# A change to a kernel

A Trainium2 kernel in Tile. Each change is traced through the code before it is run; then its result is given, and at the end why.

## The inputs

From the reference program:

~~~python
D_MODEL = 1024
BATCH = 1
SEQ = 128
DEPTH = 2
DEC_BATCH = 1
DEC_SEQ = 256
PAST_LEN = 128
GRID_W = 64
D_CONV = D_MODEL // 2
CONV_WIDTH = 31
HEAD_DIM = 64
N_HEADS_NA = D_MODEL // 128
D_NA = N_HEADS_NA * HEAD_DIM
WIN_H_MAX = 8
WIN_W = 16
QB_W = 16
KB_W = 2 * WIN_W
ROPE_BASE = 10000.0
Q_BLOCK = 128
D_GM = D_MODEL // 2
GM_CHUNK = 128
GM_GROUPS = 4
GM_CH = D_GM // GM_GROUPS
N_BRANCH = 3
D_IN = 2 * D_CONV + 3 * D_NA + 2 * D_GM + N_BRANCH * D_MODEL
N_EGROUPS = 4
EXP_PER_GROUP = 8
N_EXPERTS = N_EGROUPS * EXP_PER_GROUP
TOP_K = 2
D_EXPERT = D_MODEL // 8
ALPHA = (2 * DEPTH) ** 0.25
BETA = (8 * DEPTH) ** -0.25
LN_EPS = 1e-5
NEG_INF = -1e30
kernel_name = "hybrid_diffusion_conv_natten_gmlp_hmoe_step"
~~~

The reference program's inputs, by name, type and shape:

~~~text
x_prompt: float32 [1, 128, 1024]
x_sample: float32 [1, 256, 1024]
cache_na_k: float32 [1, 2, 128, 8, 64]
cache_na_v: float32 [1, 2, 128, 8, 64]
c: float32 [1, 1024]
c_ctx: float32 [1024]
w_ada: float32 [2, 1024, 6144]
b_ada: float32 [2, 6144]
w_in: float32 [2, 1024, 6656]
conv_dw: float32 [2, 31, 512]
conv_b: float32 [2, 512]
conv_ln_g: float32 [2, 512]
conv_ln_b: float32 [2, 512]
conv_pw: float32 [2, 512, 1024]
na_rpb: float32 [2, 8, 15, 31]
na_out: float32 [2, 512, 1024]
gm_ln_g: float32 [2, 512]
gm_ln_b: float32 [2, 512]
gm_ws: float32 [2, 4, 128, 128]
gm_bs: float32 [2, 4, 128]
gm_out: float32 [2, 512, 1024]
w_o: float32 [2, 1024, 1024]
ln1_g: float32 [2, 1024]
ln1_b: float32 [2, 1024]
rg_w: float32 [2, 1024, 4]
rg_b: float32 [2, 4]
re_w: float32 [2, 4, 1024, 8]
re_b: float32 [2, 4, 8]
moe_w1: float32 [2, 32, 1024, 128]
moe_w3: float32 [2, 32, 1024, 128]
moe_w2: float32 [2, 32, 128, 1024]
ln2_g: float32 [2, 1024]
ln2_b: float32 [2, 1024]
~~~

## The kernel

This version passes the check below. Parts that the changes do not touch are left out, as marked.

~~~python
import math
from contextlib import ExitStack
import numpy as np
import concourse.bass as bass
import concourse.tile as tile
from concourse import mybir
F32 = mybir.dt.float32
F32R = mybir.dt.float32r
BF16 = mybir.dt.bfloat16
I32 = mybir.dt.int32
U32 = mybir.dt.uint32
AF = mybir.ActivationFunctionType
# ... lines 13 to 16 left out
L = 2
D = 1024
NP, NS, T = 128, 256, 384
NT = 3
# ... lines 21 to 23 left out
NQUAD = 8
NHALF = 16
# ... lines 26 to 33 left out
C_ID, C_ONE, C_COS, C_SIN, C_I256, C_TOK, C_I32, C_I4, C_Q, C_Z = 0, 128, 256, 512, 768, 1024, 1032, 1064, 1068, 1100
NCONST = 1101
Q_DW, Q_CB, Q_CG, Q_CBB, Q_RW, Q_RB = 0, 124, 128, 132, 136, 456
NPAR = 496
def make_consts():
# ... lines 39 to 54 left out
    c[:, C_I32:C_I32 + 32] = np.arange(32)[None]
# ... lines 56 to 63 left out
class Kern:
    def __init__(self, ctx, tc, a):
# ... lines 66 to 70 left out
        self.w2_ins = {}
        self.hT_ins = {}
        self.h_ins = {}
    def bank(self, tag, bufs=2):
        return self.psum.tile([128, 512], F32, tag=tag, name="ps_" + tag, bufs=bufs)
    def mm3(self, out, whi, wlo, xhi, xlo, first, last):
        mm = self.nc.tensor.matmul
        mm(out, whi, xhi, start=first, stop=False)
        mm(out, whi, xlo, start=False, stop=False)
        mm(out, wlo, xhi, start=False, stop=last)
    def act(self, out, in_, f, **k):
        return self.nc.scalar.activation(out, in_, f, **k)
    def split(self, hi, lo, x, scale=1.0, eng=None):
        self.act(hi, x, AF.Copy, scale=scale)
        if self.late is not None:
# ... lines 86 to 90 left out
    def rstd(self, out, var):
# ... lines 92 to 94 left out
        self.rstd_ins = nc.gpsimd.tensor_tensor(out, t, self.mhalf, op=ALU.pow).ins
    def step_side(self):
        for g in list(self.side):
            try:
                next(g)
            except StopIteration:
                self.side.remove(g)
    def setup(self):
# ... lines 103 to 106 left out
        self.rawp = P("rawp", bufs=6)
        self.hp = P("hp", bufs=3)
        self.wrp = P("wrp", bufs=3)
# ... lines 110 to 116 left out
        self.con = self.cp.tile([128, NCONST], F32, name="con")
        self.first_dma(self.con[:, 0:C_ONE], a["con"][:, 0:C_ONE])
# ... lines 119 to 123 left out
        c = self.con
# ... lines 125 to 136 left out
        self.m_d = [self.dp.tile([2, 2, 2048], F32, name=f"m_d{l}") for l in range(L)]
    def setup2(self):
        nc, a = self.nc, self.a
        self.first_dma(self.con[:, C_ONE:], a["con"][:, C_ONE:])
# ... lines 141 to 149 left out
    def ada0(self, q):
        nc = self.nc
        ps = self.bank("ms")
# ... lines 153 to 160 left out
    def ada0_end(self, q):
        nc, ps = self.nc, self.adaps
        sb = self.mix.tile([128, 128], F32, tag="tmp", name="adasb", bufs=3)
        self.act(sb, ps[:, 0:128], AF.Copy)
        p2 = self.bank("ms")
        nc.tensor.transpose(p2[:, 0:128], sb, self.ident)
        mT = self.mT[0]
        nc.vector.tensor_tensor(
            mT[:, 0:16, :].rearrange("p (h q r) s -> p q h r s", h=2, r=2)[:, q],
            p2[:, 0:128].rearrange("p (h r x) -> p h r x", h=2, r=2)[:, :, :, 0:2],
            self.bT[:, 0, 0:16].rearrange("p (h q r) -> p q h r", h=2, r=2)[:, q].unsqueeze(3).to_broadcast([128, 2, 2, 2]),
            op=ALU.add)
    def ada(self, l, g):
        nc, a = self.nc, self.a
        ps = self.bank("ms")
        for kp in range(4):
# ... lines 177 to 183 left out
            yield
        sb = self.mix.tile([128, 512], F32, tag="tmp", name="adasb", bufs=3)
        self.act(sb, ps, AF.Copy)
        yield
        p2 = self.bank("ms")
# ... lines 189 to 191 left out
        nc.vector.tensor_tensor(
# ... lines 193 to 195 left out
            .unsqueeze(3).to_broadcast([128, 4, 4, 2]),
# ... lines 197 to 200 left out
        if g > 0:
# ... lines 202 to 206 left out
            for t in range(4):
                nc.gpsimd.dma_start(self.m_d[l][g - 1, :, t * 512:(t + 1) * 512], sb[32 * t:32 * t + 2, :])
        yield
    def fold_ln(self, sc, sh, par, q, name):
        nc = self.nc
        g = par[:, 8 * q:8 * q + 8].unsqueeze(2).to_broadcast([128, 8, 2])
        b = par[:, 8 * q + 8:8 * q + 16].unsqueeze(2).to_broadcast([128, 8, 2])
        o = self.sm.tile([128, 2, 8, 2], F32, tag=name, name=name, bufs=1)
        nc.vector.tensor_tensor(o[:, 0], sc, g, op=ALU.mult)
        nc.vector.tensor_tensor(o[:, 1], sc, b, op=ALU.mult)
        nc.vector.tensor_tensor(o[:, 1], o[:, 1], sh, op=ALU.add)
        return o[:, 0], o[:, 1]
    def run(self, gen):
# ... lines 220 to 225 stand in the diff
            ada = [("a", l, g, kp) for g in (1, 2) for kp in range(4)]
            if l + 1 < L:
                ada += [("a", l + 1, 0, kp) for kp in range(4)]
            for n in range(NPIECE // 4):
# ... lines 230 to 234 left out
                if n >= 1 and ada:
                    o.append(ada.pop(0))
            o += [("e", l, j) for j in range(NHALF)]
        self.order = [(*k, h) for k in o for h in range(2)]
        self.pos = {k: i for i, k in enumerate(self.order)}
        self.loaded = {}
# ... lines 241 to 247 stand in the diff
            if self.chain is not None:
                es.enter_context(self.tc.issue_after(self.chain.ins))
            self.chain = self.nc.sync.dma_start(out, in_)
    def load_first(self):
        a = self.a
        while self.first_loads:
# ... lines 254 to 257 left out
            else:
                h = int(self.first_loads[0][2]) if kind == "a" else n % 4 // 2
                k = ("a", 0, 0, n, h) if kind == "a" else ("w", 0, n // 4, h)
                if k not in self.loaded:
                    if self.nload - self.ndone >= self.NRAW:
                        return
                    self.loaded[k] = self.rawp.tile([128, 2048], F32, tag="raw", name="w_raw")
                    self.nload += 1
                c = slice(0, 2048) if kind == "a" else slice(n % 2 * 1024, (n % 2 + 1) * 1024)
                src = a["wada"][n, h] if kind == "a" else a["wst"][n // 4, h]
                self.first_dma(self.loaded[k][:, c], src[:, c])
            self.first_loads.pop(0)
    def load_to(self, n):
        if self.first_loads:
            return
        while self.nload < min(n, self.limit):
            k = self.order[self.nload]
            if k[0] == "e" and k[2] % 5 >= 3:
                w = self.wx.tile([128, 2048], F32, tag="wx", name="w_x")
            else:
                w = self.rawp.tile([128, 2048], F32, tag="raw", name="w_raw")
# ... lines 279 to 289 stand in the diff
        if j < NHALF and ("2", l, j) not in self.loaded:
            if j % 4 == 3:
                w2 = self.rp.tile([128, 2048], F32, tag="w2", name="w2")
            else:
                w2 = self.wrp.tile([128, 2048], F32, tag="wr", name="w2")
            self.w2_ins[l, j] = self.nc.sync.dma_start(w2, self.a["w2"][l * NHALF + j])
            self.loaded["2", l, j] = w2
    def get(self, k):
        self.load_to(self.pos[k] + 1)
        return self.loaded[k]
# ... lines 300 to 306 stand in the diff
        raw = self.get(("w", l, n // 4, n % 4 // 2))[:, (n % 2) * 1024:(n % 2 + 1) * 1024]
        if l == 0 and 3 <= n < 6:
            w = [self.B.tile([128, 1024], F32R, tag="B", name="wr0") for _ in range(2)]
        elif n >= NPIECE - 2:
            w = self.wx.tile([128, 2, 1024], F32R, tag="wx", name="w_l")
            w = [w[:, 0, :], w[:, 1, :]]
        else:
            w = self.wrp.tile([128, 2, 1024], F32R, tag="wr", name="wr")
            w = [w[:, 0, :], w[:, 1, :]]
        if l > 0 and n < 3:
            with self.tc.issue_after((self.x2_ins, self.h_ins[3], self.h_ins[6])[n].ins):
# ... lines 318 to 321 left out
        if n % 2 == 1:
            if self.late is not None:
# ... lines 324 to 335 left out
    def make_hT(self, l, x, q=None):
# ... lines 337 to 346 left out
        for d in range(8) if q is None else (2 * q, 2 * q + 1):
            ps = self.bank("ms" if l == 0 else ("sc", "tp")[d % 2])
# ... lines 349 to 358 left out
    def start(self, x):
        nc, mT = self.nc, self.mT[0]
        acc = [self.bank(t) for t in ("mm", "mm", "sc", "sc", "tp", "tp")]
# ... lines 362 to 369 left out
        def high(q):
            for d in (2 * q, 2 * q + 1):
                ps = self.bank("ms")
# ... lines 373 to 378 left out
        def low(q):
            for d in (2 * q, 2 * q + 1):
                nc.vector.tensor_tensor(self.hlo[:, d, :], hs.pop(d), self.hhi[:, d, :].bitcast(F32), op=ALU.subtract)
        def warm(n):
            zero = self.mix.tile([128, 512], F32, tag="tmp", name="zero", bufs=3)
            nc.vector.memset(zero, 0.0)
            for _ in range(n):
# ... lines 386 to 390 left out
        def low_part(n):
            for f in late.pop(n):
# ... lines 393 to 395 left out
        with self.tc.manual_schedule(engines={e.engine for e in (nc.tensor, nc.scalar, nc.vector)}):
# ... lines 397 to 399 left out
    def mm_ws(self, w, nk, ndb, rhi, rlo):
        wv = [z.rearrange("p (k c) -> p k c", k=nk) for z in w]
        out = []
        for b in range(ndb):
            ps = self.bank("mm")
# ... lines 405 to 409 left out
    def mm_ts(self, w, kh, ps, xhi, xlo, tiles=range(NT)):
        wv = [z.rearrange("p (k c) -> p k c", k=4) for z in w]
        for i in tiles:
            o = ps[i][:, 0:256]
            for k in range(4):
                kk = kh * 4 + k
                st, en = kh == 0 and k == 0, kh == 1 and k == 3
                mm = self.nc.tensor.matmul
                s = slice(i * 128, (i + 1) * 128)
                mm(o, xhi[:, kk, s], wv[0][:, k, :], start=st, stop=False)
                mm(o, xhi[:, kk, s], wv[1][:, k, :], start=False, stop=False)
                mm(o, xlo[:, kk, s], wv[0][:, k, :], start=False, stop=en)
    def conv(self, l):
# ... lines 423 to 425 left out
        for d in range(4):
            acc = self.mix.tile([128, W], F32, tag="cacc", name="cacc", bufs=1)
            pad = self.pad[:, d, :]
            for j in range(KTAP):
# ... lines 430 to 434 left out
                if j % 4 == 3:
                    yield
# ... lines 437 to 439 left out
            yield
# ... lines 441 to 447 left out
        yield
        mu = self.bank("ms")
# ... lines 450 to 455 left out
        yield
        vr = self.bank("ms")
# ... lines 458 to 461 left out
        nc.gpsimd.tensor_tensor(sd, sd, self.mhalf.to_broadcast([128, NT]), op=ALU.pow)
        yield
# ... lines 464 to 466 left out
        rs = self.bank("ms")[:, :T]
        nc.tensor.matmul(rs, self.one512, dg, start=True, stop=True)
        yield
# ... lines 470 to 473 left out
        for d in range(4):
# ... lines 475 to 482 left out
            yield
        self.br_conv = (hi, lo)
    def gmlp(self, l):
# ... lines 486 to 488 left out
        nc.sync.dma_start(gw[:, 512:1024], a["bs"][l:l + 1, :].to_broadcast([128, 512]))
        gb = self.B.tile([128, 1024], F32, tag="B", name="gmgb")
        nc.sync.dma_start(gb, a["gmgb"][l:l + 1, :].to_broadcast([128, 1024]))
# ... lines 492 to 494 left out
        yield
# ... lines 496 to 502 left out
        yield
        for i in range(NT):
            nc.vector.tensor_scalar(v[:, i, :], v[:, i, :], mv[:, i, 0:1], rs[:, i:i + 1],
                                    op0=ALU.subtract, op1=ALU.mult)
            nc.gpsimd.tensor_tensor(v[:, i, :], v[:, i, :], gb[:, 0:512], op=ALU.mult)
            nc.vector.tensor_tensor(v[:, i, :], v[:, i, :], gb[:, 512:1024], op=ALU.add)
            yield
        hi = self.B.tile([128, 4, T], F32R, tag="B", name="gmhi")
        lo = self.B.tile([128, 4, T], F32R, tag="B", name="gmlo")
        for g in range(4):
            ps = self.bank("ms")
# ... lines 514 to 517 left out
            nc.vector.tensor_tensor(t.rearrange("p (n q) -> p n q", n=NT),
                                    ps[:, :T].rearrange("p (n q) -> p n q", n=NT),
                                    gw[:, 512 + g * 128:512 + (g + 1) * 128].unsqueeze(1).to_broadcast([128, NT, 128]),
# ... lines 521 to 525 left out
    def attn(self, l, j):
# ... lines 527 to 568 left out
        S = []
# ... lines 570 to 617 left out
    def mixer(self, l):
# ... lines 619 to 629 left out
        gates = {}
# ... lines 631 to 655 left out
        for n, it in enumerate(seq):
# ... lines 657 to 740 left out
            elif kind == "p":
# ... lines 742 to 749 left out
                pss = self.mm_ws(w, 4, 2, *self.cur)
# ... lines 751 to 788 left out
    def open_ln1(self, l):
# ... lines 790 to 793 left out
        self.wx = P("wx", bufs=4)
# ... lines 795 to 798 left out
        rows = self.rows = {}
        md = self.m_d[l]
        def load(name, src, pool):
            t = pool.tile([128, 1024], F32, tag=name if pool is self.lp else "row", name=name, bufs=1 if pool is self.lp else 2)
# ... lines 803 to 808 left out
        xs = [self.wx.tile([128, 2, D], F32, tag="wx", name="xs") for _ in range(2)]
        self.xs = [xs[0][:, 0], xs[0][:, 1], xs[1][:, 0]]
        src = a["x"] if l == 0 else self.x_d
        nc.sync.dma_start(xs[0], src[0:256, :].rearrange("(i p) c -> p i c", p=128))
        nc.sync.dma_start(xs[1][:, 0], src[256:T, :])
        g = load("lg", a["ln"][l * 4:l * 4 + 1, :], self.mo)
        b = load("lb", a["ln"][l * 4 + 1:l * 4 + 2, :], self.mo)
        for s in range(2):
            load(f"sc2{s}", md[1, s:s + 1, 0:1024], self.lp)
            load(f"sh2{s}", md[0, s:s + 1, 1024:2048], self.lp)
        for s in range(2):
            sc, sh = rows[f"sc2{s}"], rows[f"sh2{s}"]
# ... lines 821 to 825 left out
    def route_consts(self, l):
        nc, mo, par = self.nc, self.mo, self.par
        mT = self.mT[l]
        G, B = self.fold_ln(mT[:, 32:40, :], mT[:, 24:32, :], self.lnT[:, l, :], 0, "rf")
# ... lines 830 to 832 left out
        for s in range(2):
            tb = self.lp.tile([128, 8, 40], F32, tag="t", name="tb", bufs=2)
            nc.vector.tensor_tensor(self.rwG[:, s], rw, G[:, :, s:s + 1].to_broadcast([128, 8, 40]), op=ALU.mult)
            nc.vector.tensor_tensor(tb, rw, B[:, :, s:s + 1].to_broadcast([128, 8, 40]), op=ALU.mult)
            nc.vector.tensor_reduce(two[:, 0, s, :], self.rwG[:, s].rearrange("p k e -> p e k"), axis=AX.X, op=ALU.add)
            nc.vector.tensor_reduce(two[:, 1, s, :], tb.rearrange("p k e -> p e k"), axis=AX.X, op=ALU.add)
        ps = self.bank("ms")
        nc.tensor.matmul(ps[:, 0:160], self.one512, two.rearrange("p z s e -> p (z s e)"), start=True, stop=True)
        self.S = mo.tile([128, 2, NT, 40], F32, tag="SE", name="S")
        pv = ps[:, 0:160].rearrange("p (z s e) -> p z s e", z=2, s=2)
        for i in range(NT):
            nc.vector.tensor_scalar(self.S[:, :, i, :], pv[:, :, 1 if i == 0 else 0, :], 512.0, None, op0=ALU.mult)
        nc.vector.tensor_tensor(self.S[:, 1], self.S[:, 1], par[:, Q_RB:Q_RB + 40].unsqueeze(1).to_broadcast([128, NT, 40]),
                                op=ALU.add)
    def ln1_part(self, l, cc, ps, i, between=()):
        nc = self.nc
        cs = slice(cc * 256, (cc + 1) * 256)
        g1 = self.rows["g11" if i == 0 else "g10"]
# ... lines 851 to 858 left out
    def logit_tr(self, cc, i, ps):
        nc = self.nc
        if cc == 0 and i == 0:
            self.lg = self.bank("ms")
            self.rT = {}
            nc.tensor.matmul(self.lg[:, 0:120], self.one512, self.cT[:, 0:4, 2:32], start=True, stop=False, skip_group_check=True)
# ... lines 865 to 870 left out
    def logit_mm(self, cc, i):
        rT = self.rT.pop((cc, i))
        for k in range(2):
            self.nc.tensor.matmul(self.lg[:, i * 40:(i + 1) * 40], rT[:, k, :], self.rwG[:, 1 if i == 0 else 0, cc * 2 + k, :],
                                  start=False, stop=False, skip_group_check=True)
    def ln1_tile(self, l, i):
        nc, sm, mo = self.nc, self.sm, self.mo
        if i == 0:
            self.mv1 = sm.tile([128, NT, 2], F32, tag="mv1", name="mv1", bufs=1)
            self.rs1 = mo.tile([128, NT], F32, name="rs1")
            self.nm1 = mo.tile([128, NT], F32, name="nm1")
            self.nmean = mo.tile([128, NT], F32, name="nmean")
        nc.vector.bn_aggr(self.mv1[:, i, :], self.st1[:, i, :, :])
        self.rstd(self.rs1[:, i:i + 1], self.mv1[:, i, 1:2])
        nc.vector.tensor_scalar(self.nmean[:, i:i + 1], self.mv1[:, i, 0:1], -1.0, None, op0=ALU.mult)
    def last_col(self, l, w0, w1):
        nc, rows = self.nc, self.rows
        V, G = nc.vector, nc.gpsimd
# ... lines 889 to 891 left out
        def prod(i, h):
            if h == 0:
                ts[i] = self.bank(("sc", "tp", "mm")[i])
            self.mm_ts((w0, w1)[h], h, ts, self.mhi, self.mlo, (i,))
        def norm(i):
            self.act(t[i], self.r[:, i, :], AF.Identity, scale=self.rs1[:, i:i + 1], bias=self.nm1[:, i:i + 1])
        def nmul(i):
            G.tensor_tensor(self.nm1[:, i:i + 1], self.nmean[:, i:i + 1], self.rs1[:, i:i + 1], op=ALU.mult)
        def gain(eng, i, z=slice(0, D)):
            eng.tensor_tensor(t[i][:, z], t[i][:, z], rows["sc20"][:, z], op=ALU.mult)
        def bias(eng, i, z=slice(0, D)):
            eng.tensor_tensor(t[i][:, z], t[i][:, z], rows["sh20"][:, z], op=ALU.add)
# ... lines 904 to 907 left out
        with self.tc.manual_schedule(engines={e.engine for e in (V, G, nc.scalar, nc.tensor)}):
# ... lines 909 to 915 left out
            V.scalar_tensor_tensor(t[0], self.r[:, 0, :], self.nmean[:, 0:1], rows["sc21"], op0=ALU.add, op1=ALU.mult)
# ... lines 917 to 923 left out
            V.scalar_tensor_tensor(t[0], t[0], self.rs1[:, 0:1], rows["sh21"], op0=ALU.mult, op1=ALU.add)
# ... lines 925 to 931 left out
            self.logit = self.mo.tile([128, NT, 40], F32, name="logits")
# ... lines 933 to 951 left out
            t[2] = rows["g11"]
# ... lines 953 to 958 left out
            self.route(l, self.logit[:, :, 8:40])
            self.oh0 = self.onehot(0)
# ... lines 961 to 966 left out
    def warm(self, n):
        ps = self.bank("mm")
        for _ in range(n):
            self.nc.tensor.matmul(ps[:, 0:256], self.ident, self.con[:, 0:256], start=True, stop=True)
    def logits(self, i, step):
        V = self.nc.vector
        t = self.logit[:, i, :]
        if step == 0:
            V.scalar_tensor_tensor(t, self.S[:, 0, i, :], self.nmean[:, i:i + 1], self.lg[:, i * 40:(i + 1) * 40], op0=ALU.mult, op1=ALU.add)
        else:
            V.scalar_tensor_tensor(t, t, self.rs1[:, i:i + 1], self.S[:, 1, i, :], op0=ALU.mult, op1=ALU.add)
    def top(self, i):
        self.nc.vector.max(self.m8[:, i, :], self.logit[:, i, 0:8])
    def top_index(self, i):
        self.nc.vector.max_index(self.i8[:, i, :], self.m8[:, i, :], self.logit[:, i, 0:8])
    def route(self, l, el):
        nc, sm, mo = self.nc, self.sm, self.mo
        S = lambda name, shape, dt=F32: mo.tile([128, *shape], dt, name=name)
        N6 = 2 * NT
        m8, i8 = self.m8, self.i8
        lpt = lambda name, shape: self.lp.tile([128, *shape], F32, name=name)
        e8, j8 = S("e8", (NT, 8)), S("j8", (NT, 8), U32)
        gi = i8[:, :, 0]
        pen = lpt("pen", (NT, 4))
        nc.vector.tensor_tensor(pen, self.con[:, C_I4:C_I4 + 4].unsqueeze(1).to_broadcast([128, NT, 4]),
                                gi.unsqueeze(2).to_broadcast([128, NT, 4]), op=ALU.not_equal)
        em = lpt("em", (NT, 32))
        nc.vector.scalar_tensor_tensor(em.rearrange("p i (g e) -> p i g e", g=4),
                                       pen.unsqueeze(3).to_broadcast([128, NT, 4, 8]), NEG,
# ... lines 996 to 1002 left out
        nc.vector.tensor_tensor(E, self.con[:, C_I32:C_I32 + NE].unsqueeze(1).unsqueeze(1).to_broadcast([128, NT, 2, NE]),
                                ei.unsqueeze(3).to_broadcast([128, NT, 2, NE]), op=ALU.is_equal)
        Eb = S("Eb", (NT, NE), BF16)
        self.Eb_ins = nc.vector.tensor_tensor(Eb, E[:, :, 0, :], E[:, :, 1, :], op=ALU.add)
        pc = self.bank("ms")
# ... lines 1008 to 1015 left out
        nc.vector.tensor_tensor(pr, pc[:, 0:96].rearrange("p (i e) -> p i e", i=NT).unsqueeze(2).to_broadcast([128, NT, 2, NE]),
                                E, op=ALU.mult)
        self.rank = rank = S("rank", (NT, 2))
        nc.vector.tensor_reduce(rank.rearrange("p i c -> p (i c)"), pr.rearrange("p i c e -> p (i c) e"), axis=AX.X, op=ALU.add)
        self.sid = sid = S("sid", (NT, 2))
        ovf = S("ovf", (NT, 2))
        self.ovf_ins = nc.vector.tensor_scalar(ovf, rank, float(CAP), BIG, op0=ALU.is_ge, op1=ALU.mult)
        nc.vector.scalar_tensor_tensor(sid, ei, float(CAP), rank, op0=ALU.mult, op1=ALU.add)
        nc.vector.tensor_tensor(sid, sid, ovf, op=ALU.add)
        self.pc, self.m8, self.e8 = pc, m8, e8
# ... lines 1026 to 1036 stand in the diff
        with self.tc.issue_after(self.evac_ins.ins):
            self.act(ex, ex, AF.Exp)
        self.act(S("dum", (1,)), ex[:, 0, 0:1], AF.Silu)
        se = S("se", (NT, 2))
        nc.vector.tensor_reduce(se[:, :, 0], ex[:, :, 0:4], axis=AX.X, op=ALU.add)
        nc.vector.tensor_reduce(se[:, :, 1], ex[:, :, 4:6], axis=AX.X, op=ALU.add)
        nc.vector.reciprocal(se, se)
        nc.vector.tensor_tensor(se[:, :, 0], se[:, :, 0], se[:, :, 1], op=ALU.mult)
        self.W = S("W", (NT, 2))
        nc.vector.tensor_tensor(self.W, ex[:, :, 4:6], se[:, :, 0:1].to_broadcast([128, NT, 2]), op=ALU.mult)
    def second(self):
# ... lines 1048 to 1053 stand in the diff
        nb = S("nb", (NQUAD, 4))
        nc.gpsimd.memset(nb, 0.0)
        V.tensor_copy(nb[:, :, 1:4], full[:, :, 0:3])
        V.tensor_tensor(nb[:, :, 2:4], nb[:, :, 2:4], full[:, :, 0:2], op=ALU.add)
        V.tensor_tensor(nb[:, :, 3:4], nb[:, :, 3:4], full[:, :, 0:1], op=ALU.add)
        tb = S("tbl", (2, NE))
        t0 = tb[:, 0].rearrange("p (q e) -> p q e", e=4)
        V.tensor_scalar(t0, nb, 2.0, BIG, op0=ALU.is_ge, op1=ALU.mult)
        V.scalar_tensor_tensor(t0, nb, float(CAP), t0, op0=ALU.mult, op1=ALU.add)
        V.scalar_tensor_tensor(tb[:, 1], tb[:, 0], float(-CAP), self.con[:, C_Q:C_Q + NE], op0=ALU.add, op1=ALU.add)
        V.tensor_scalar(tb[:, 0], tb[:, 0], float(-CAP), None, op0=ALU.add)
        E6 = self.E.rearrange("p i c e -> p (i c) e")
        pr = self.ep.tile([128, 2, N6, NE], F32, tag="ys2", name="pr2", bufs=1)
        V.tensor_tensor(pr, E6.unsqueeze(1).to_broadcast([128, 2, N6, NE]), tb.unsqueeze(2).to_broadcast([128, 2, N6, NE]), op=ALU.mult)
        self.sB = sB = S("sB", (2, N6))
        V.tensor_reduce(sB.rearrange("p z n -> p (z n)"), pr.rearrange("p z n e -> p (z n) e"), axis=AX.X, op=ALU.add)
        rank = self.rank.rearrange("p i c -> p (i c)")
        m = S("m", (2, N6))
        V.tensor_scalar(m[:, 0], rank, float(CAP), BIG, op0=ALU.is_lt, op1=ALU.mult)
        V.tensor_scalar(m[:, 1], rank, float(2 * CAP), BIG, op0=ALU.is_ge, op1=ALU.mult)
        V.tensor_tensor(m[:, 0], m[:, 0], rank, op=ALU.add)
        V.tensor_tensor(m[:, 0], m[:, 0], m[:, 1], op=ALU.add)
        V.tensor_tensor(sB, sB, m[:, 0:1].to_broadcast([128, 2, N6]), op=ALU.add)
        for J in range(2):
            V.tensor_scalar(self.sidj[:, 4 + J, :], sB[:, 1], -256.0 * J, None, op0=ALU.add)
        w = S("wh", (2, NQUAD, 4))
        for i in range(2):
            V.scalar_tensor_tensor(w[:, i], nb, float(i), full, op0=ALU.is_equal, op1=ALU.mult)
        V.tensor_tensor(w, w, self.con[:, C_I4:C_I4 + 4].unsqueeze(1).unsqueeze(1).to_broadcast([128, 2, NQUAD, 4]), op=ALU.mult)
        wi = S("wi", (NQUAD, 2))
        V.tensor_reduce(wi.rearrange("p q i -> p i q"), w, axis=AX.X, op=ALU.add)
        self.who = S("who", (NQUAD, 2), I32)
        V.tensor_copy(self.who, wi)
        V.tensor_scalar(w[:, 0], nb, 2.0, float(CAP), op0=ALU.is_ge, op1=ALU.mult)
        V.tensor_tensor(w[:, 0], w[:, 0], cnt, op=ALU.add)
        self.most = S("most", (1,), I32)
        V.tensor_reduce(self.most, w[:, 0].rearrange("p q e -> p (q e)"), axis=AX.X, op=ALU.max)
    def slots(self):
        nc, mo, ep = self.nc, self.mo, self.ep
        N6 = 2 * NT
        RO = ep.tile([128, 2, N6, 128], F32R, tag="xT", name="RO", bufs=2)
        V = ep.tile([128, N6, 3 * NE], F32R, tag="ys", name="V", bufs=2)
        rank = self.rank.rearrange("p i c -> p (i c)")
        i64 = self.con[:, C_I256:C_I256 + 64]
        nc.vector.tensor_tensor(RO[:, 0].rearrange("p n (t r) -> p n t r", t=4),
                                i64[:, 0:32].unsqueeze(1).unsqueeze(1).to_broadcast([128, N6, 4, 32]),
                                rank.unsqueeze(2).unsqueeze(3).to_broadcast([128, N6, 4, 32]), op=ALU.is_equal)
        for z in range(2):
            nc.vector.tensor_tensor(RO[:, 1].rearrange("p n (i z r) -> p n i z r", i=2, z=2)[:, :, :, z, :],
                                    i64.rearrange("p (i r) -> p i r", i=2).unsqueeze(1).to_broadcast([128, N6, 2, 32]),
                                    self.sB[:, 0].unsqueeze(2).unsqueeze(3).to_broadcast([128, N6, 2, 32]), op=ALU.is_equal)
        E6 = self.E.rearrange("p i c e -> p (i c) e")
        nc.vector.tensor_tensor(V[:, :, 0:NE], E6,
                                self.con[:, C_TOK:C_TOK + N6].unsqueeze(2).to_broadcast([128, N6, NE]), op=ALU.mult)
        EW = ep.tile([128, N6, NE], F32, tag="ys", name="EW", bufs=2)
        nc.vector.tensor_tensor(EW, E6, self.W.rearrange("p i c -> p (i c)").unsqueeze(2).to_broadcast([128, N6, NE]),
# ... lines 1110 to 1112 left out
        ps = self.bank("ms")
        for z in range(2):
            for n in range(N6):
                nc.tensor.matmul(ps[:, z * 96:z * 96 + 96], RO[:, z, n, :], V[:, n, :], start=n == 0, stop=n == N6 - 1)
        sl = mo.tile([128, 6 * NE], F32, name="sl")
        nc.vector.tensor_copy(sl, ps[:, 0:6 * NE])
        val = mo.tile([128, 2, NQUAD], F32, name="val")
        gate = self.gate = mo.tile([128, 2, NQUAD], F32, name="gate")
# ... lines 1121 to 1125 left out
        red = mo.tile([128, 3, NQUAD], F32, name="red")
# ... lines 1127 to 1129 left out
        zc = self.con[:, C_Z:C_Z + 1]
        self.tokf = tokf = mo.tile([128, 2, 3], F32, name="tokf")
        ends = val[:, :, NQUAD - 1]
# ... lines 1133 to 1138 left out
        c2 = mo.tile([128, 2, NQUAD], F32, name="c2")
        z = mo.tile([128, 2, NQUAD], F32, name="z")
# ... lines 1141 to 1143 left out
        self.dst = mo.tile([128, 2, NQUAD], I32, name="dst")
        nc.vector.tensor_tensor(val, val, z, op=ALU.add)
        nc.vector.tensor_copy(self.dst[:, 0, :], val[:, 0, :])
        nc.vector.scalar_tensor_tensor(self.dst[:, 1, :], val[:, 1, :], 2.0, zc.to_broadcast([128, NQUAD]), op0=ALU.mult, op1=ALU.add)
    def onehot(self, J):
        nc = self.nc
        iota = self.con[:, C_I256:C_I256 + 256]
        oh = self.ohp.tile([128, NT, 256], F32R, tag="oh", name="oh", bufs=1)
        sj = self.sidj[:, J, :] if J else self.sid.rearrange("p i c -> p (i c)")
# ... lines 1153 to 1155 left out
                                                         op0=ALU.is_equal, op1=ALU.add)
        if J == 0:
            self.oh0_ins = self.oh_ins
        return oh
# ... lines 1160 to 1165 stand in the diff
        def evac(xT, z, ps):
            o = xT[:, z * 2:z * 2 + 2, :].rearrange("p d t -> p (d t)")
            if z % 2 == 0:
                self.evac_ins = self.act(o, ps, AF.Copy)
            else:
                nc.vector.tensor_copy(o, ps)
        def slot_rows(J):
            tag, bufs = ("xT", 2) if J < 4 else ("xB", 1)
            return ep.tile([128, 8, 256], F32, tag=tag, name=tag, bufs=bufs)
# ... lines 1175 to 1180 stand in the diff
                    d = z * 2 + d2
                    n = 0
                    for i in range(NT):
                        for t in (self.thi, self.tlo):
                            nc.tensor.matmul(ps[:, d2 * 256:(d2 + 1) * 256], t[:, i, d * 128:(d + 1) * 128], oh[:, i, :],
# ... lines 1186 to 1192 stand in the diff
            def mm(i, t, ds, first, last):
                for d in ds:
                    nc.tensor.matmul(ps[d // 2][:, d % 2 * 256:(d % 2 + 1) * 256], t[:, i, d * 128:(d + 1) * 128], oh[:, i, :],
                                     start=first and d % 2 == 0, stop=last and d % 2 == 1, skip_group_check=True)
            for n, (i, t) in enumerate(((0, self.thi), (1, self.thi), (0, self.tlo), (1, self.tlo))):
                mm(i, t, range(8), n == 0, False)
            mm(2, self.thi, range(8), False, False)
            mm(2, self.tlo, range(8), False, True)
            for z in range(4):
                evac(xT, z, ps[z])
            return xT
        def weights(q, kq):
            return self.get(("e", l, 2 * q + kq // 2, kq % 2)).rearrange("p (e k c) -> p e k c", e=4, k=2)
        def copies(w, who, n):
            hv = ep.tile([128, 2, 512], F32, tag="hv", name="hv", bufs=2)
            for i in range(2):
                src = w[:, bass.ds(who[i], 1)].rearrange("p o k c -> p (o k c)")
                if (n + i) % 3 == 2:
                    self.act(hv[:, i, :], src, AF.Copy)
                else:
                    nc.vector.tensor_copy(hv[:, i, :], src)
            return hv
        def up_first(ps, q, kq, xT):
            w = weights(q, kq)
            for kk in range(2):
                k = 2 * kq + kk
                for e in range(4):
                    c = q % 2 * 128 + e * 32
                    nc.tensor.matmul(ps[e * 32:(e + 1) * 32, 0:256], xT[:, k, c:c + 32], w[:, e, kk, :],
                                     start=k == 0, stop=k == 7, skip_group_check=True)
        def up_second(ps, q, kq, xB, who):
            hv = copies(weights(q, kq), who, kq).rearrange("p i (k c) -> p i k c", k=2)
            for kk in range(2):
                k = 2 * kq + kk
                for t in range(4):
                    i, h = t // 2, t % 2
                    c = q % 4 * 64 + i * 32
                    nc.tensor.matmul(ps[t * 32:(t + 1) * 32, 256:384], xB[:, k, c:c + 32], hv[:, i, kk, h * 128:(h + 1) * 128],
                                     start=False, stop=k == 7, skip_group_check=True)
            self.done()
        def hidden(ps):
            pv = ps[:, 0:384].rearrange("p (h m f) -> p h m f", h=3, m=2)
# ... lines 1235 to 1240 stand in the diff
                nc.tensor.matmul(pt[h * 64:(h + 1) * 64, 128:192].rearrange("p (i r) -> p i r", i=2), hid[:, 2, :], ident4[:, :, h, :],
                                 start=True, stop=True)
            hT = ep.tile([128, 192], F32, tag="hidT", name="hidT", bufs=2)
            nc.vector.tensor_copy(hT, pt[:, 0:192])
            return hT
        def down_mm(q, hT, who, tag="sc"):
            hv = []
            for z in range(2):
                w2 = self.loaded["2", l, 2 * q + z].rearrange("p (e c) -> p e c", e=4)
                po = self.bank(tag)
                for e in range(4):
                    nc.tensor.matmul(po[e * 32:(e + 1) * 32, :], hT[:, e * 32:(e + 1) * 32], w2[:, e, :], start=True, stop=True)
                hv.append(copies(w2.unsqueeze(2), who, z))
                yield po, z
            po = self.bank(tag)
            for z in range(2):
                for t in range(4):
                    i, h = t // 2, t % 2
                    nc.tensor.matmul(po[t * 32:(t + 1) * 32, z * 256:(z + 1) * 256], hT[:, 128 + i * 32:160 + i * 32],
                                     hv[z][:, i, h * 256:(h + 1) * 256], start=True, stop=True)
            yield po, 2
        def scatter(view, rows, dst, n):
            ins = nc.gpsimd.indirect_dma_start(
                out=view, out_offset=bass.IndirectOffsetOnAxis(ap=dst, axis=0),
                in_=rows, in_offset=None, bounds_check=n - 1, oob_is_err=False)
# ... lines 1266 to 1271 stand in the diff
            for po, z in down_mm(q, hT, who):
                if z == 0:
                    self.act(yv[:, :, 0, :], po.rearrange("p (h c) -> p h c", h=2), AF.Copy, scale=self.gate[:, 0, q:q + 1])
                elif z == 1:
                    nc.vector.tensor_scalar(yv[:, :, 1, :], po.rearrange("p (h c) -> p h c", h=2), self.gate[:, 0, q:q + 1], None, op0=ALU.mult)
                    scatter(self.y_d, ys, self.dst[:, 0, q:q + 1], 2 * T)
                else:
                    y2 = ep.tile([128, 512], F32, tag="ys2", name="ys2", bufs=1)
                    self.act(y2, po, AF.Copy, scale=self.gate[:, 1, q:q + 1])
                    scatter(self.y_d.rearrange("t (h c) -> (t h) c", h=2), y2, self.dst[:, 1, q:q + 1], 4 * T)
            for z in range(2):
                self.load_w2(l, 2 * q + z + 4)
        def down_keep(q, hT, who):
            ys = ep.tile([128, 2, D], F32R, tag="xT", name="ysk", bufs=2)
            y2 = ep.tile([128, 2, 512], F32R, tag="ys", name="ysk2", bufs=2)
            yv = ys.rearrange("p n (h z c) -> p n h z c", h=2, z=2)
            for po, z in down_mm(q, hT, who):
                g = self.gate[:, z // 2, q:q + 1]
                if z < 2:
                    hi, lo, src = yv[:, 0, :, z, :], yv[:, 1, :, z, :], po.rearrange("p (h c) -> p h c", h=2)
                else:
                    hi, lo, src = y2[:, 0, :], y2[:, 1, :], po
                self.act(hi, src, AF.Copy, scale=g)
# ... lines 1295 to 1331 stand in the diff
        o12 = self.ohp.tile([128, 2, T], F32R, tag="oh", name="oT", bufs=1)
        oT = [o0, o12[:, 0, :], o12[:, 1, :]]
        for k in range(3):
            nc.vector.tensor_scalar(oT[k][:, 0:256], iota, self.tokf[:, 0, k:k + 1], None, op0=ALU.is_equal)
            nc.vector.tensor_scalar(oT[k][:, 256:T], iota[:, 0:128], self.tokf[:, 1, k:k + 1], None, op0=ALU.is_equal)
        ys, y2 = down_keep(q, hT, who[q])
        ps = [[self.bank(("tp", "mm", "sc")[i]) for z in range(2)] for i in range(NT)]
        with tc.manual_schedule(engines={nc.tensor.engine}):
            for i in range(NT):
                for z in range(2):
                    c = slice(i * 128, (i + 1) * 128)
                    for n in range(2):
                        nc.tensor.matmul(ps[i][z], oT[0][:, c], ys[:, n, z * 512:(z + 1) * 512], start=n == 0, stop=False)
                    for n in range(2):
# ... lines 1346 to 1362 stand in the diff
        with tc.If(most > 2 * CAP):
            wo = self.wrp.tile([128, 2048], F32, tag="wr", name="wo")
            part = lambda c, n: wo[:, c:c + NT * n].rearrange("p (i e) -> p i e", i=NT)
            ix, gw = part(512, NE).bitcast(I32), part(640, NE)
            ixc, gwc, ov = part(768, 4).bitcast(I32), part(780, 4), wo[:, 792:794]
            for i in range(NT):
# ... lines 1369 to 1371 left out
                tok = self.con[:, C_TOK + 2 * i:C_TOK + 2 * i + 1]
# ... lines 1373 to 1382 left out
            t01 = ep.tile([128, 2, D], F32, tag="xT", name="t01", bufs=2)
            t2 = ep.tile([128, 2, D], F32, tag="xT", name="t2", bufs=2)
            tT = [t01[:, 0, :], t01[:, 1, :], t2[:, 0, :]]
            for i in range(NT):
                t = t2[:, 1, :]
                nc.vector.tensor_tensor(t, self.thi[:, i, :].bitcast(F32), self.tlo[:, i, :].bitcast(F32), op=ALU.add)
                for d in range(8):
                    ps = self.bank("tp")
                    nc.tensor.transpose(ps[:, 0:128], t[:, d * 128:(d + 1) * 128], self.ident)
                    nc.vector.tensor_copy(tT[i][:, d * 128:(d + 1) * 128], ps[:, 0:128])
            with tc.For_i(0, NQUAD, 1) as it:
                nc.vector.tensor_copy(ixc, ix[:, :, bass.ds(it * 4, 4)])
                nc.vector.tensor_copy(gwc, gw[:, :, bass.ds(it * 4, 4)])
                w = [self.wx.tile([128, 2048], F32, tag="wx", name="w_ov") for _ in range(4)]
                for h in range(4):
                    nc.sync.dma_start(w[h], a["w13"][bass.ds(it * 2 + (l * NHALF + h // 2), 1), h % 2].rearrange("o p c -> p (o c)"))
                w2 = [self.rawp.tile([128, 2048], F32, tag="raw", name="w2_ov") for _ in range(2)]
                for z in range(2):
                    nc.sync.dma_start(w2[z], a["w2"][bass.ds(it * 2 + (l * NHALF + z), 1)].rearrange("o p c -> p (o c)"))
                for e in range(4):
                    for i in range(NT):
                        ps = self.bank("mm")
# ... lines 1405 to 1409 left out
                        hid = ep.tile([128, 2, 64], F32, tag="hid", name="hidov", bufs=1)
                        self.act(hid, pv[:, :, 0, :], AF.Silu)
                        nc.vector.tensor_tensor(hid, hid, pv[:, :, 1, :], op=ALU.mult)
                        pt = self.bank("ms")
                        nc.tensor.transpose(pt[:, 0:128], hid.rearrange("p h f -> p (h f)"), self.ident)
                        hT = wo[:, 256:384]
                        nc.vector.tensor_copy(hT, pt[:, 0:128])
                        yo = wo[:, 1024:1024 + D]
                        yv = yo.rearrange("p (h z c) -> p h z c", h=2, z=2)
                        for z in range(2):
                            po = self.bank("sc")
                            nc.tensor.matmul(po, hT, w2[z][:, e * 512:(e + 1) * 512], start=True, stop=True)
# ... lines 1422 to 1429 left out
            t = self.rawp.tile([128, 2, D], F32, tag="raw", name="yy")
            nc.sync.dma_start(t, self.y_d.rearrange("(c t) d -> t c d", c=2)[i * 128:(i + 1) * 128])
            self.yy.append(t)
    def ln2(self, l, ps):
        nc, a, sm = self.nc, self.a, self.sm
        V, G = nc.vector, nc.gpsimd
        x2 = self.hp.tile([128, NT, D], F32, tag="H", name="x2")
        last = l == L - 1
        yy, rows = self.yy, self.rows
        Z = [slice(0, 512), slice(512, 1024)]
        st = [sm.tile([128, 6], F32, tag="st2", name="st2", bufs=3) for _ in range(NT)]
# ... lines 1441 to 1447 left out
        def mul(i, z):
            V.tensor_tensor(r[i][:, Z[z]], ps[i][z], rows["g20"][:, Z[z]], op=ALU.mult)
# ... lines 1450 to 1462 left out
        def end1(i):
            V.scalar_tensor_tensor(r[i], r[i], nm[i], rows["l2g"], op0=ALU.add, op1=ALU.mult)
        def end2(i):
            for z in Z:
                V.scalar_tensor_tensor(r[i][:, z], r[i][:, z], rs[i], rows["l2b"][:, z], op0=ALU.mult, op1=ALU.add)
                out(i, z)
        with self.tc.manual_schedule(engines={e.engine for e in (V, G, nc.scalar, nc.tensor)}):
            pair(G, 0, 1)
            with self.tc.issue_after(self.lo_ins.ins):
# ... lines 1472 to 1474 left out
            V.tensor_tensor(r[0], r[0], rows["g21"], op=ALU.mult)
# ... lines 1476 to 1479 left out
            with self.tc.issue_after(self.comb_ins.ins):
# ... lines 1481 to 1496 left out
            if last:
                G.tensor_tensor(r[0], r[0], rows["l2g"], op=ALU.mult)
# ... lines 1499 to 1502 left out
                for z in (1, 0):
                    G.tensor_tensor(r[0][:, Z[z]], r[0][:, Z[z]], rows["l2b"][:, Z[z]], op=ALU.add)
# ... lines 1505 to 1511 left out
        self.load_to(self.ndone + self.NRAW)
        return x2
    def spill(self, l, x):
        nc, a = self.nc, self.a
        rows = []
        for k in (2, 3):
            t = self.B.tile([128, D], F32, tag="B", name=f"l2{k}")
            nc.sync.dma_start(t, a["ln"][l * 4 + k:l * 4 + k + 1, :].to_broadcast([128, D]))
            rows.append(t)
        with self.tc.issue_after(self.lo_ins.ins):
            for i in range(NT):
                nc.gpsimd.tensor_tensor(x[:, i, :], x[:, i, :], rows[0], op=ALU.mult)
                nc.gpsimd.tensor_tensor(x[:, i, :], x[:, i, :], rows[1], op=ALU.add)
                nc.gpsimd.dma_start(self.x_d[i * 128:(i + 1) * 128, :], x[:, i, :])
    def moe(self, l):
# ... lines 1527 to 1532 left out
        self.ep = st.enter_context(tc.tile_pool(name=f"ep{l}", bufs=1, reuse_waits="tile"))
        ps = self.experts(l)
        if l == L - 1:
            t = self.rawp.tile([128, 2, D], F32, tag="raw", name="l2")
            for k, name in enumerate(("l2g", "l2b")):
                self.rows[name] = t[:, k, :]
                nc.sync.dma_start(t[:, k, :], a["ln"][l * 4 + 2 + k:l * 4 + 3 + k, :].to_broadcast([128, D]))
        else:
            self.limit = self.pos["w", l + 1, 0, 1] + 1
            self.load_to(self.limit)
# ... lines 1543 to 1564 left out
def layout(inp):
# ... lines 1566 to 1571 left out
    o["con"], o["tri"] = make_consts()
# ... lines 1573 to 1690 left out
~~~

## The check

Each version is built for the chip and then run in the instruction-level simulator with its race detector on. The run must end, and the outputs must be finite and agree with the reference within bounds. A version can fail by a data race, a semaphore race, a deadlock, NaN or inf, wrong values, a read of memory that it has not written, or a refusal by the build. The simulator fills memory that was never written with NaN and refuses most reads of bytes that still belong to an earlier tile. Tile gives a tile its slot at its first write; tiles of one tag take their slots in the order in which the code first writes them, while other ready work may be reordered; a deadlock over slots is found when the kernel is built.

## Change 1, to the kernel above

~~~diff
--- before.py
+++ after.py
@@ -220,6 +220,7 @@
         for _ in gen:
             pass
     NRAW = 6
+    ahead = NRAW
     def start_stream(self):
         o = []
         for l in range(L):
@@ -241,7 +242,6 @@
         self.nload = 0
         self.ndone = 0
         self.limit = self.pos["w", 1, 0, 0]
-        self.last_load = None
         self.prepped = {}
     def first_dma(self, out, in_):
         with ExitStack() as es:
@@ -279,11 +279,7 @@
             src = {"a": lambda: self.a["wada"][(k[1] * 3 + k[2]) * 4 + k[3], k[4]],
                    "w": lambda: self.a["wst"][k[1] * (NPIECE // 4) + k[2], k[3]],
                    "e": lambda: self.a["w13"][k[1] * NHALF + k[2], k[3]]}[k[0]]()
-            if k[0] == "e" and k[2] >= NHALF - 2:
-                with self.tc.issue_after(self.w2_ins[k[1], NHALF - 3].ins):
-                    self.nc.sync.dma_start(w, src)
-            else:
-                self.last_load = self.nc.sync.dma_start(w, src)
+            self.nc.sync.dma_start(w, src)
             self.loaded[k] = w
             self.nload += 1
     def load_w2(self, l, j):
@@ -300,7 +296,7 @@
     def done(self):
         self.ndone += 1
         self.load_first()
-        self.load_to(self.ndone + self.NRAW)
+        self.load_to(self.ndone + self.ahead)
     def prep(self, l, n):
         if n >= NPIECE or (l, n) in self.prepped:
             return
@@ -1026,11 +1022,6 @@
     def gates(self, lg):
         nc, mo, pc, m8, e8 = self.nc, self.mo, self.pc, self.m8, self.e8
         S = lambda name, shape, dt=F32: mo.tile([128, *shape], dt, name=name)
-        sid, N6 = self.sid, 2 * NT
-        self.sidj = S("sidj", (8, N6))
-        self.sidj_ins = nc.vector.scalar_tensor_tensor(self.sidj, self.con[:, C_I32:C_I32 + 8].unsqueeze(2).to_broadcast([128, 8, N6]),
-                                       -256.0, sid.rearrange("p i c -> p (i c)").unsqueeze(1).to_broadcast([128, 8, N6]),
-                                       op0=ALU.mult, op1=ALU.add)
         ex = S("ex", (NT, 6))
         nc.vector.tensor_tensor(ex[:, :, 0:4], lg[:, :, 0:4], m8[:, :, 0:1].to_broadcast([128, NT, 4]), op=ALU.subtract)
         nc.vector.tensor_tensor(ex[:, :, 4:6], e8[:, :, 0:2], e8[:, :, 0:1].to_broadcast([128, NT, 2]), op=ALU.subtract)
@@ -1048,6 +1039,9 @@
         nc, mo, V = self.nc, self.mo, self.nc.vector
         S = lambda name, shape, dt=F32: mo.tile([128, *shape], dt, name=name)
         N6 = 2 * NT
+        self.sidj = S("sidj", (6, N6))
+        V.scalar_tensor_tensor(self.sidj[:, 0:4], self.con[:, C_I32:C_I32 + 4].unsqueeze(2).to_broadcast([128, 4, N6]), -256.0,
+                               self.sid.rearrange("p i c -> p (i c)").unsqueeze(1).to_broadcast([128, 4, N6]), op0=ALU.mult, op1=ALU.add)
         cnt = self.pc[:, 96:128].rearrange("p (q e) -> p q e", e=4)
         full = S("full", (NQUAD, 4))
         V.tensor_scalar(full, cnt, float(CAP), None, op0=ALU.is_gt)
@@ -1160,6 +1154,7 @@
     def experts(self, l):
         nc, mo, ep, tc = self.nc, self.mo, self.ep, self.tc
         scat = []
+        aff = self.affine(l, scat)
         iota = self.con[:, C_I256:C_I256 + 256]
         ident4 = self.ident.rearrange("p (i z r) -> p i z r", i=2, z=2)
         engines = [nc.vector.engine, nc.scalar.engine]
@@ -1175,6 +1170,7 @@
         def gather(J):
             oh = self.onehot(J)
             xT = slot_rows(J)
+            yield xT
             for z in range(4):
                 ps = self.bank("tp")
                 for d2 in range(2):
@@ -1186,7 +1182,7 @@
                                              start=n == 0, stop=n == 5)
                             n += 1
                 evac(xT, z, ps)
-            return xT
+                yield
         def gather0(oh):
             xT = slot_rows(0)
             ps = [self.bank(("tp", "sc")[z % 2]) for z in range(4)]
@@ -1235,6 +1231,8 @@
             hid = ep.tile([128, 3, 64], F32, tag="hid", name="hid", bufs=1)
             self.act(hid, pv[:, :, 0, :], AF.Silu)
             nc.vector.tensor_tensor(hid, hid, pv[:, :, 1, :], op=ALU.mult)
+            return hid
+        def hidden_T(hid):
             pt = self.bank("ms")
             nc.tensor.transpose(pt[:, 0:128], hid[:, 0:2, :].rearrange("p h f -> p (h f)"), self.ident)
             for h in range(2):
@@ -1266,6 +1264,7 @@
             for o in scat:
                 tc.declare_no_dep(ins.ins, o.ins, reason="rows of other slots")
             scat.append(ins)
+            next(aff, None)
         def down(q, hT, who):
             ys = ep.tile([128, D], F32, tag="ys", name="ys", bufs=2)
             yv = ys.rearrange("p (h z c) -> p h z c", h=2, z=2)
@@ -1295,37 +1294,54 @@
                 self.lo_ins = nc.vector.scalar_tensor_tensor(lo, src, g, hi.bitcast(F32), op0=ALU.mult, op1=ALU.subtract)
             return ys, y2
         self.load_w2(l, 3)
-        xT = gather0(self.oh0)
-        self.gates(self.logit)
-        with tc.issue_after(self.oh0_ins.ins):
-            self.second()
-        _, who = nc.values_load_multi_w_load_instructions(
-            self.who[0:1].rearrange("p q i -> p (q i)"), engines=engines, min_val=0, max_val=3,
-            skip_runtime_bounds_check_because="a place among four, worked out as one")
-        who = [who[2 * q:2 * q + 2] for q in range(NQUAD)]
-        self.slots()
-        xB = gather(4)
-        for q in range(NQUAD - 1):
-            ps = self.bank("mm")
+        self.ahead = self.NRAW + 4
+        self.load_to(self.ndone + self.ahead)
+        with tc.manual_schedule(engines={nc.tensor.engine}):
+            xT = gather0(self.oh0)
+            with tc.issue_after(self.oh0_ins.ins):
+                self.second()
+            _, who = nc.values_load_multi_w_load_instructions(
+                self.who[0:1].rearrange("p q i -> p (q i)"), engines=engines, min_val=0, max_val=3,
+                skip_runtime_bounds_check_because="a place among four, worked out as one")
+            who = [who[2 * q:2 * q + 2] for q in range(NQUAD)]
+            gb = gather(4)
+            xB = next(gb)
+            self.gates(self.logit)
+            pss = [self.bank("mm") for _ in range(2)]
+            for q in range(2):
+                for kq in range(4):
+                    up_first(pss[q], q, kq, xT)
+            self.run(gb)
             for kq in range(4):
-                up_first(ps, q, kq, xT)
-                up_second(ps, q, kq, xB, who[q])
-            hT = hidden(ps)
-            if q % 2 == 0:
-                nx = gather(q // 2 + 1) if q < 6 else None
-            else:
-                xT = nx
-            if q == 3:
-                xB = gather(5)
-            down(q, hT, who[q])
-            if q == 0:
-                self.affine(l, scat[0])
-        q = NQUAD - 1
-        ps = self.bank("mm")
-        for kq in range(4):
-            up_first(ps, q, kq, xT)
-            up_second(ps, q, kq, xB, who[q])
-        hT = hidden(ps)
+                up_second(pss[0], 0, kq, xB, who[0])
+            hid = hidden(pss[0])
+            self.slots()
+            g, hT, fill = None, {}, None
+            for q in range(NQUAD):
+                if q % 2 == 0 and q < NQUAD - 2:
+                    g = gather(q // 2 + 1)
+                    nx = next(g)
+                if q > 0:
+                    ps = pss[1] if q == 1 else self.bank("mm")
+                    for kq in range(4):
+                        if q > 1:
+                            up_first(ps, q, kq, xT)
+                        up_second(ps, q, kq, xB, who[q])
+                    hid = hidden(ps)
+                    if q == 3:
+                        self.run(g)
+                        gb = gather(5)
+                        xB = next(gb)
+                        self.run(gb)
+                    down(q - 1, hT.pop(q - 1), who[q - 1])
+                hT[q] = hidden_T(hid)
+                if g is not None:
+                    for _ in range(2):
+                        next(g, None)
+                    if q % 2 == 1:
+                        xT, g = nx, None
+            q, hT = NQUAD - 1, hT.pop(NQUAD - 1)
+        self.ahead = self.NRAW
         self.overflow(l)
         self.load_yy(l)
         o0 = ep.tile([128, T], F32R, tag="hv", name="oT0", bufs=2)
@@ -1346,17 +1362,20 @@
                         self.comb_ins = nc.tensor.matmul(ps[i][z], oT[1 + z][:, c], y2[:, n, :], start=False, stop=n == 1 and i == 0)
         return ps
     def affine(self, l, scat):
-        nc, a, md = self.nc, self.a, self.m_d[l]
-        with self.tc.issue_after(scat.ins):
-            for i in range(NT):
-                nc.gpsimd.tensor_scalar(self.r[:, i, :], self.r[:, i, :], self.nmean[:, i:i + 1], self.rs1[:, i:i + 1],
-                                        op0=ALU.add, op1=ALU.mult)
-                nc.gpsimd.tensor_tensor(self.r[:, i, :], self.r[:, i, :], self.rows["lg"], op=ALU.mult)
-                nc.gpsimd.tensor_tensor(self.r[:, i, :], self.r[:, i, :], self.rows["lb"], op=ALU.add)
+        nc, md, rows = self.nc, self.m_d[l], self.rows
+        for i in range(NT):
+            r = self.r[:, i, :]
+            for k in range(3):
+                with self.tc.issue_after(scat[-1].ins):
+                    if k == 0:
+                        nc.gpsimd.tensor_scalar(r, r, self.nmean[:, i:i + 1], self.rs1[:, i:i + 1], op0=ALU.add, op1=ALU.mult)
+                    else:
+                        nc.gpsimd.tensor_tensor(r, r, rows["lg" if k == 1 else "lb"], op=ALU.mult if k == 1 else ALU.add)
+                yield
         for s in range(2):
             t = self.mo.tile([128, D], F32, tag="row", name=f"g2{s}", bufs=2)
             nc.sync.dma_start(t, md[1, s:s + 1, 1024:2048].to_broadcast([128, D]))
-            self.rows[f"g2{s}"] = t
+            rows[f"g2{s}"] = t
     def overflow(self, l):
         nc, a, mo, ep, tc = self.nc, self.a, self.mo, self.ep, self.tc
         most = nc.values_load(self.most[0:1, 0:1], min_val=0, max_val=T + CAP)
~~~

### Trace

1. The diff, in order.
- `ahead = NRAW`: new class attribute, 6.
- `start_stream`: `last_load` goes.
- `load_to`: the `issue_after(w2_ins...)` on the last four expert loads goes; tags "raw" (6) and "wx" (4) are touched.
- `done`: look-ahead is `self.ahead`.
- `gates`: loses `sidj` (8 rows), `sid`, `N6`.
- `second`: makes `sidj` with 6 rows and fills rows 0..3.
- `experts`: `aff` generator; `gather` becomes a generator with five yields; `hidden` splits into `hidden` and `hidden_T`; `scatter` steps `aff`.
- Main part: look-ahead 10, PE in manual order, quads 0 and 1 up first, `down` one quad late. Tags xT(2), xB(1), oh(1), hv(2), hid(1), hidT(2), ys(2); banks mm, ms, sc, tp, two each.
- `affine`: nine yielded GpSimd steps, then two "row" tiles (2).

2. Is every row of `sidj` written before it is read? `onehot(0)` reads `self.sid`. `second()` writes rows 0:4 as j*(-256)+sid, and later `self.sidj[:, 4 + J, :]` for J=0,1. The first reader is `gather(4)`, created after `second()`. Readers are J = 4,1,2,5,3, so six rows suffice. `route` sets `self.sid` earlier. The rest of `gates` names `lg`, `m8`, `e8`, `ex`, `se`, but not `sid`, `sidj` or `N6`. Whether a left-out line names `sidj_ins` or `last_load` is not shown; no printed line does.

3. Does `gates` still find its inputs? Its Exp is issued after `self.evac_ins`, set in `gather0` at z=0 and 2. At that point `gather(4)` has run only to `yield xT`, so no later evacuation has replaced it. `self.W` is produced in `gates` and read in `slots()`, which comes after. Closed.

4. Are the gather generators fully run? Nexts: the first returns xT, the next four do z=0..3.
- J=4: `self.run(gb)` does all four before `up_second(pss[0], ...)`.
- J=1: q=0 does z=0,1; q=1 does z=2,3; then `xT, g = nx, None`, used at q=2.
- J=2: q=2 does z=0,1; at q=3 `self.run(g)` finishes it before `gather(5)` writes oh. The later `next(g, None)` calls meet an exhausted generator, harmless.
- J=3: q=4 and q=5, used at q=6 and 7.
xB of J=4 serves q=0..3 through `q % 4 * 64`; J=5 overwrites it after `up_second` of q=3 and serves q=4..7. Each xT is complete before its first `up_first`.

5. Can slots of xT, oh or xB deadlock under PE program order? The xT order is xT0, RO, xT1, xT2, xT3, then t01 and t2 of `overflow`, then ysk. xT1 needs xT0, whose last reads (`up_first` of q=0,1) stand earlier. xT2 at q=2 needs RO, read in `slots()` before q=0. xT3 at q=4 needs xT1, read through q=3. The oh order 0,4,1,2,5,3 has each predecessor's matmuls earlier on PE. No reader of an old tile stands behind its successor's consumer.

6. Does splitting up_first from up_second break accumulation? For q=0 and 1, all `up_first` (start at k=0, columns 0:256) run, then `up_second` with `start=False` on columns 256:384. The Trainium skill's PSUM page says a first_mm clears the bits of the whole 2 KiB bank on the quadrants written, and a matmul without it overwrites where the bit is clear. The four `e` starts at k=0 cover four quadrants, so the first `up_second` per column overwrites and the later ones add. For pss[1] the gap is longer, but no other start touches that bank: gathers use tp, down uses sc, `slots` and `hidden_T` use ms. `hidden(pss[0])` reads another bank than pss[1]. The third mm tile, at q=2, needs pss[0], read by `hidden` already.

7. hid has one slot: `hidden(q)` writes it after `hidden_T(q-1)` read it; for q=0 it crosses `slots()` and the first `next` of `gather(1)`. hidT has two: hT[q-1] is consumed by `down(q-1)` just before `hidden_T(q)`. Final line: the right side `NQUAD - 1, hT.pop(NQUAD - 1)` is evaluated before `hT` is rebound, so entry 7 exists. `down` runs for 0..6, the last quad goes to `down_keep`, as before.
In `down_mm`, two hv tiles live until the z=2 matmuls. `up_second(q)` stands wholly before `down(q-1)`, so its hv tiles are read by earlier PE instructions.
The o0 tile plus the two copies of `down_keep` would be three hv tiles against a printed 2; that sequence is unaltered by the diff and its shown lines do not settle how the slots are granted, so it stays an uncertainty rather than a finding.

8. Does the look-ahead of 10 fit? Tiles e0..e5 (j=0,1,2) are raw, e6..e9 (j=3,4) are wx: exactly 6 and 4. The first burst of `up_first` needs e0..e7 at once, with no `done`: it fits. `done` for e0 requests e10 (j=5, raw), which takes the slot of e0. Middle: done(6) requests e16 (j=8, wx), slot of e6. Last: done(21) requests e31 (j=15, raw), slot of e21. Each request follows the last read of its old tile. The earlier wx users, `xs` and `w_l`, are consumed by the mixer. For layer 0, `limit = pos["w",1,0,0]` stops the stream after e31; `self.ahead` returns to 6.

9. Does w2 still arrive? Tiles 0..3 serve down(0) and down(1). down(0) requests 4,5, whose wr slots are those of 0,1; down(1) requests 6 (slot of 2) and 7 (w2 tag); down(5) requests 14,15. An e-load ahead on the SP queue waits for the `up_first` and `up_second` reads of the old tile, which are written before the down and need no new w2. The dropped `issue_after` carried order only: a NoSync edge. No cycle.

10. Does `affine` complete? `aff` is made before any scatter and starts at the first `next(aff, None)`, when `scat[-1]` exists. Seven downs give 14 scatters. Nexts 1..9 do the nine steps; next 10, in down(4), allocates g20 and g21. "row" then held lg and lb, whose last reads are in steps 8 and 9, earlier in code. `ln2` reads both after the loop. The operations on `self.r` keep subtract-mean, scale, gain, bias per tile.

11. Could the register loads stall? `who` is loaded by Vector and Scalar after `second()`, which needs `pc` and `sid` from `route`, not later PE work. `pc` in ms is read there, before `slots` and `hidden_T` want ms banks. Manual order covers PE only, and closes before `overflow` and its `If`.

12. Weighing: every new access finds its writer and each slot its release. The riskiest is the burst that holds e0..e7 with ten loads in flight; `if k[0] == "e" and k[2] % 5 >= 3` closes it, as it splits ten tiles 6 and 4. Unseen uses of the removed names and the hv count leave some doubt. The forecast is a pass.

Verdict before the run: it passes the check (chance of passing: 80 in 100).

### Result

The version passed the check. It also gave the right result on a Trainium2 chip.

## Why change 1 passed

A near version deadlocked:

~~~text
DeadlockException: Deadlock detected!
Tile g20_5325 (needed by I-5326, InstDMACopy from kernel.py::1376) is waiting for a slot of tag 'row' of pool 'mo0' (bufs=2); all of that tag's slots are held by lb_3487, lg_3485.
Tile w_x_5060 (needed by I-5061, InstDMACopy from kernel.py::282) is waiting for a slot of tag 'wx' of pool 'wx0' (bufs=4); all of that tag's slots are held by w_x_4538, w_x_4551, w_x_4660, w_x_4681.
Tile oh_4892 (needed by I-4893, InstTensorScalarPtr from kernel.py::1148) is waiting for a slot of tag 'oh' (without tag= or offset=, a tile's tag is its name) of pool 'mo0' (bufs=1); all of that tag's slots are held by oh_4632.
[cut]
~~~

From that version to this one:

~~~diff
--- before.py
+++ after.py
@@ -1330,4 +1330,5 @@
                     hid = hidden(ps)
                     if q == 3:
+                        self.run(g)
                         gb = gather(5)
                         xB = next(gb)
@@ -1337,5 +1338,5 @@
                 if g is not None:
                     for _ in range(2):
-                        next(g)
+                        next(g, None)
                     if q % 2 == 1:
                         xT, g = nx, None
~~~

The tightest place is the single `oh` slot (`bufs=1`) under `manual_schedule(engines={nc.tensor.engine})`, which keeps PE in written order. At q=2, `gather(2)` gets its first `next` plus two more, so its matmuls for z=0 and 1 are written and those for z=2 and 3 are not.

At q=3, `gather(5)` writes a new `oh` through `onehot(J)`. In this version `self.run(g)` first writes the remaining matmuls of `gather(2)`. The old `oh` therefore has its last reader ahead of every matmul that needs the new one.

The near version lacks that line. `gather(5)`'s matmuls would stand on PE before z=2 and 3 of `gather(2)`. The new `oh` waits for those late readers, and they wait on PE behind matmuls that need the new `oh`. The message shows `oh_4892` waiting while `oh_4632` holds the only slot. These are likely the tiles of J=5 and J=2, since it does not name J. The waits of `w_x_5060` and `g20_5325` are likely consequences: later `done()` loads and scatter-ordered `affine` steps sit behind the blocked PE.

`next(g, None)` goes with the fix, because a bare `next(g)` on the exhausted generator would raise StopIteration. The deciding rule comes from the code and the slot rule given under the check, and the message confirms the wait.

The trace in hindsight. Step 4 decided it ("`self.run(g)` finishes it before `gather(5)` writes oh"), with step 5's order 0,4,1,2,5,3.

Step 7 is false in "its shown lines do not settle how the slots are granted". In `down_mm`, `for z in range(2)` reads `hv[0]` in four matmuls before any needs `hv[1]`. So `o0` and one copy fill the two slots, and the second copy can follow. Its "two hv tiles live until the z=2 matmuls" need not both be held.

Step 12 is false in "The riskiest is the burst that holds e0..e7": the near run points to `oh`.

The pass settles the doubt over removed names that step 2 left to unseen lines, and the hv doubt.

To carry over. When a gather becomes a generator under a manual PE order and its one-hot tile has one slot, check that every matmul of the old tile is written before the first matmul that needs the next one.
